# A change to a kernel

A Trainium2 kernel in raw Bass. Each change is traced through the code before it is run; then its result is given, and at the end why.

## The inputs

From the reference program:

~~~python
D_MODEL = 1024
BATCH = 1
SEQ = 512
DEPTH = 1
GRID_W = 64
CTX_LEN = 256
D_MIX = D_MODEL
EPS = 1e-6
ML_W = D_MIX // 2
ML_HEADS = 4
ML_DH = ML_W // ML_HEADS
ML_CHUNK = 64
CONV_W = 3
ML_COLS = 4 * ML_W + 4 * ML_HEADS
RW_W = D_MIX - ML_W
RW_DH = 64
RW_HEADS = RW_W // RW_DH
RW_LORA_W = 64
RW_LORA_A = 64
RW_LORA_G = 160
RW_LN_EPS = 64e-5
RW_COLS = 3 * RW_W + 2 * RW_LORA_W + 2 * RW_LORA_A + RW_LORA_G
RW_SPLITS = (RW_W, 2 * RW_W, 3 * RW_W, 3 * RW_W + 2 * RW_LORA_W, 3 * RW_W + 2 * RW_LORA_W + 2 * RW_LORA_A)
P_IN = ML_COLS + RW_COLS
N_EXPERTS = 16
EC_FACTOR = 2
D_EXPERT = 2816
kernel_name = "hybrid_mlstm_rwkv7_ecmoe_dit"
F32 = jnp.float32
_drawn_inputs = setup_inputs
def setup_inputs(seed: int = 0) -> dict:
    key = jax.random.key(seed)
    ks = iter(jax.random.split(key, 40))
    nrm = lambda shape, s: jax.random.normal(next(ks), shape, F32) * s
    L = DEPTH
    f_bias = jnp.linspace(3.0, 6.0, ML_HEADS, dtype=F32)
    zb = jnp.zeros((ML_HEADS,), F32)
    gate_base = jnp.concatenate([zb, f_bias, zb, f_bias])
    return {
        "x": nrm((BATCH, SEQ, D_MODEL), 1.0),
        "c": nrm((BATCH, D_MODEL), 1.0),
        "ctx": nrm((BATCH, CTX_LEN, D_MODEL), 1.0),
        "c_ctx": nrm((D_MODEL,), 1.0),
        "mod_w": nrm((L, D_MODEL, 6 * D_MODEL), 0.5 * D_MODEL ** -0.5),
        "mod_b": nrm((L, 6 * D_MODEL), 0.02),
        "norm1_g": 1.0 + nrm((L, D_MODEL), 0.05),
        "w_in": nrm((L, D_MODEL, P_IN), D_MODEL ** -0.5),
        "ml_conv_w": nrm((L, CONV_W, 2 * ML_W), CONV_W ** -0.5),
        "ml_conv_b": nrm((L, 2 * ML_W), 0.02),
        "ml_gate_b": gate_base + nrm((L, 4 * ML_HEADS), 0.1),
        "ml_norm_g": 1.0 + nrm((L, ML_W), 0.05),
        "rw_mu": jax.random.uniform(next(ks), (L, 2, RW_COLS), F32, 0.05, 0.45),
        "rw_w0": jnp.linspace(-6.0, 1.0, RW_W, dtype=F32) + nrm((L, 2, RW_W), 0.1),
        "rw_w_up": nrm((L, 2, RW_LORA_W, RW_W), 0.1 * RW_LORA_W ** -0.5),
        "rw_a0": nrm((L, 2, RW_W), 0.1),
        "rw_a_up": nrm((L, 2, RW_LORA_A, RW_W), 0.1 * RW_LORA_A ** -0.5),
        "rw_g_up": nrm((L, RW_LORA_G, RW_W), RW_LORA_G ** -0.5),
        "rw_k_k": 0.85 + nrm((L, RW_W), 0.05),
        "rw_k_a": 1.0 + nrm((L, RW_W), 0.05),
        "rw_r_k": nrm((L, RW_HEADS, RW_DH), 0.1),
        "rw_ln_g": 1.0 + nrm((L, RW_W), 0.05),
        "rw_ln_b": nrm((L, RW_W), 0.02),
        "w_out": nrm((L, D_MIX, D_MODEL), D_MIX ** -0.5),
        "norm2_g": 1.0 + nrm((L, D_MODEL), 0.05),
        "router_w": nrm((L, D_MODEL, N_EXPERTS), D_MODEL ** -0.5),
        "exp_w1": nrm((L, N_EXPERTS, D_MODEL, D_EXPERT), D_MODEL ** -0.5),
        "exp_w3": nrm((L, N_EXPERTS, D_MODEL, D_EXPERT), D_MODEL ** -0.5),
        "exp_w2": nrm((L, N_EXPERTS, D_EXPERT, D_MODEL), D_EXPERT ** -0.5),
        "final_g": 1.0 + nrm((D_MODEL,), 0.05),
    }
def setup_inputs(seed=0):
    import zlib
    import numpy as np
    out = dict(_drawn_inputs(seed))
    spreads = {}
    factors = {'mod_b': 3.11,
     'norm1_g': 4.067,
     'ml_conv_b': 64.0,
     'ml_norm_g': 7.904,
     'rw_w_up': 8.0,
     'rw_a0': 8.0,
     'rw_a_up': 8.0,
     'rw_k_k': 14.944,
     'rw_k_a': 4.091,
     'rw_ln_g': 7.755,
     'rw_ln_b': 64.0,
     'norm2_g': 5.322}
    for name, (base, spread) in spreads.items():
        noise = np.random.default_rng([zlib.crc32(name.encode()), seed]).standard_normal(out[name].shape)
        drawn = base * np.exp(spread * noise) if base else spread * noise
        out[name] = __import__('jax').numpy.asarray(drawn.astype(out[name].dtype))
    for name, factor in factors.items():
        out[name] = (out[name] * factor).astype(out[name].dtype)
    return out
~~~

## The kernel

This version passes the check below. Parts that the changes do not touch are left out, as marked.

~~~python
from contextlib import ExitStack
import concourse.bass as bass
from concourse import mybir
F32 = mybir.dt.float32
ALU = mybir.AluOpType
ACT = mybir.ActivationFunctionType
X = mybir.AxisListType.X
P = 128
D = 1024
KD = D // P
TL, TC = 512, 256
TT = TL + TC
NL, NC = TL // P, TC // P
GW = 64
GR = TL // GW
EPS = 1e-6
# ... lines 17 to 28 left out
VECS = {}
def _plan_vectors():
    for tile, names in enumerate((
        (("c", 8), ("c_ctx", 8), ("mod_b", 48), ("norm1_g", 8), ("norm2_g", 8), ("final_g", 8),
# ... lines 33 to 35 left out
    )):
        at = 0
        for name, n in names:
            VECS[name] = (tile, at, n)
            at += n
        assert at <= P
_plan_vectors()
class Space:
    def __init__(self, nc, ctx):
        self.nc, self.ctx, self.sems = nc, ctx, []
        ctx.callback(self.clear_sems)
    def sb(self, name, shape, dt=F32):
        return self.ctx.enter_context(self.nc.sbuf_tensor(name, shape, dt))
    def ps(self, name, shape, dt=F32):
        return self.ctx.enter_context(self.nc.psum_tensor(name, shape, dt))
# ... lines 51 to 67 left out
def front(nc, t, keep, ms, Q):
    with ExitStack() as ctx:
        m = Space(nc, ctx)
        SLOTS = 3
        ring = m.sb("w_ring", [P, SLOTS, KD * 512])
        vrow = m.sb("vec_rows", [P, 2, P])
        xt = m.sb("x_tokens", [P, NL + NC, D])
# ... lines 75 to 77 left out
        ss = m.sb("row_squares", [P, NL + NC])
        rt = m.sb("row_root", [P, NL + NC])
        rs = m.sb("row_rstd", [P, NL + NC])
        modl = m.sb("mod_latent", [P, 48])
        modc = m.sb("mod_context", [P, 16])
        s1 = m.sb("scale1", [P, 2, KD])
        bsrc = m.sb("bcast_source", [P, 44])
# ... lines 85 to 91 left out
        ps = m.ps("front_psum", [P, 8, 512])
        vec_in, x_in, gate_in, gbias_in = m.sem("vec_in"), m.sem("x_in"), m.sem("gate_in"), m.sem("gbias_in")
        ring_in = [m.sem(f"ring_in{i}") for i in range(SLOTS)]
        ring_used = m.sem("ring_used")
        vec_zero, ident_ok, vec_T, cols_ok = m.sem("vec_zero"), m.sem("ident_ok"), m.sem("vec_T"), m.sem("cols_ok")
        silu_ok, s1_ok, bsrc_ok, bT = m.sem("silu_ok"), m.sem("s1_ok"), m.sem("bsrc_ok"), m.sem("bT")
        sq_ok, root_ok, xs_ok = m.sem("sq_ok"), m.sem("root_ok"), m.sem("xs_ok")
        rstd_ok = m.sem("rstd_ok")
        xT_mm, xnl_ok, xnc_ok = m.sem("xT_mm"), m.sem("xnl_ok"), m.sem("xnc_ok")
        proj_mm, proj_out, staged = m.sem("proj_mm"), m.sem("proj_out"), m.sem("staged")
        wg_ok, dch, gch, fin, acc_done = m.sem("wg_ok"), m.sem("dve_chain"), m.sem("pool_chain"), m.sem("front_out"), m.sem("acc_done")
        act_chain = m.sem("act_chain")
        col = keep["col"]
        def cv(name, j=0, n=1):
            tile, at, _ = VECS[name]
            return col[:, tile, at + j:at + j + n]
# ... lines 108 to 125 stand in the diff
                last_of[task[2]] = i
        def has_ctx(kind, j):
            return kind in ("gate", "k") or (kind == "rw" and 4 <= j < 14)
        def two_banks(i):
            return 2 * (i % 3), 2 * (i % 3) + 1
        block = ctx.enter_context(nc.Block())
        @block.sync
        def _(sp):
            sp.wait_ge(vec_zero, 1)
            nvec = 0
            for name, (tile, at, n) in VECS.items():
                if name in ("mu_prev", "mu_next"):
                    j = 0 if name == "mu_prev" else 1
                    mu = t["rw_mu"][0, j]
                    sp.dma_start(vrow[at:at + 15, tile, :], mu[0:1920].rearrange("(r p) -> r p", p=P)).then_inc(vec_in, 16)
                    sp.dma_start(vrow[at + 15:at + 16, tile, 0:32], mu[1920:1952].rearrange("(r p) -> r p", r=1)).then_inc(vec_in, 16)
                    nvec += 2
                    continue
                src = {"c": lambda: t["c"][0], "c_ctx": lambda: t["c_ctx"], "final_g": lambda: t["final_g"]}.get(name, lambda: t[name][0])()
                if len(src.shape) == 2:
                    src = src.rearrange("a b -> (a b)")
# ... lines 147 to 165 stand in the diff
            link = Chain(g, gch)
            ident = keep["ident"]
            link(nc.gpsimd.memset(ident[:], 0.0))
# ... lines 169 to 183 stand in the diff
        @block.tensor
        def _(pe):
            ident = keep["ident"]
            pe.wait_ge(ident_ok, 1)
            pe.wait_ge(vec_in, 16 * NVEC)
            for i in range(2):
# ... lines 190 to 202 stand in the diff
                    pe.wait_ge(xnl_ok, k - 2)
                    pe.wait_ge(xnc_ok, k - 2)
                b0, b1 = two_banks(k)
                for i in range(NL + NC):
# ... lines 207 to 217 stand in the diff
                if kind == "gate":
                    pe.wait_ge(wg_ok, 2 + j)
                else:
                    pe.wait_ge(ring_in[n % SLOTS], 16 * (n // SLOTS + 1))
                if kind in "vo":
                    for k in range(KD):
                        lhs = xnl[:, k, j * P:(j + 1) * P] if j < NL else xnc[:, k, (j - NL) * P:(j - NL + 1) * P]
                        last = pe.matmul(ps[:, b0, :], lhs, slot(n)[:, k, :], start=(k == 0), stop=(k == KD - 1))
                else:
                    wsrc = wg if kind == "gate" else slot(n)
                    for k in range(KD):
                        last = pe.matmul(ps[0:w, b0, :], wsrc[:, k, c0:c0 + w], xnl[:, k, :], start=(k == 0), stop=(k == KD - 1))
                    if has_ctx(kind, j):
# ... lines 231 to 236 stand in the diff
            a.activation(csil[:, 0, :], cv("c", 0, 8), ACT.Silu)
            a.activation(csil[:, 1, :], cv("c_ctx", 0, 8), ACT.Silu).then_inc(silu_ok, 1)
            for i in range(NL + NC):
                a.wait_ge(x_in, 16 * (NL + NC))
                if i >= 1:
                    a.wait_ge(sq_ok, i)
                a.activation(junk, xt[:, i, :], ACT.Square, accum_out=ss[:, i:i + 1]).then_inc(sq_ok, 1)
            a.wait_ge(sq_ok, NL + NC)
            a.activation(rt[:], ss[:], ACT.Sqrt, scale=1.0 / D, bias=keep["eps"][:, 0:1]).then_inc(root_ok, 1)
            a.wait_ge(s1_ok, 1)
            for k in range(KD):
                a.wait_ge(xT_mm, k + 1)
                b0, b1 = two_banks(k)
                a.activation(xnc[:, k, :], ps[:, b1, 0:TC], ACT.Identity, scale=s1[:, 1, k:k + 1],
                             bias=modc[:, k:k + 1]).then_inc(xnc_ok, 1)
            nst, nac = 0, 0
            link = Chain(a, act_chain)
            for i, (kind, j, n, c0, w) in enumerate(tasks):
                b0, b1 = two_banks(i)
                if kind == "gate":
                    a.wait_ge(gbias_in, 16 * 4)
                    a.wait_ge(proj_mm, i + 1)
# ... lines 259 to 261 left out
                elif kind in "qk":
# ... lines 263 to 266 left out
                    a.wait_ge(proj_mm, i + 1)
                    s_ = nst % 3
                    last = a.activation(acc[:, s_, TC:TT], ps[:, b0, :], ACT.Identity, scale=cv("ml_conv_w", 8 + o), bias=cv("ml_conv_b", o))
                    if kind == "k":
                        last = a.activation(acc[:, s_, 0:TC], ps[:, b1, 0:TC], ACT.Identity, scale=cv("ml_conv_w", 8 + o), bias=cv("ml_conv_b", o))
# ... lines 272 to 277 left out
                elif kind == "v":
                    a.wait_ge(proj_mm, i + 1)
                    it = j + NC if j < NL else j - NL
                    a.copy(keep["mv"][:, it, :, 0:MLD], bank(ps, b0).rearrange("p (h d) -> p h d", h=MLH)).then_inc(proj_out, 1)
                elif kind == "o":
                    a.wait_ge(proj_mm, i + 1)
                    a.activation(keep["mo"][:, j, :], bank(ps, b0), ACT.Sigmoid).then_inc(proj_out, 1)
                else:
# ... lines 286 to 288 left out
                    a.wait_ge(proj_mm, i + 1)
# ... lines 290 to 293 left out
                        last = a.copy(zst[0:w, s_, 0:TC], ps[0:w, b1, 0:TC])
                    last.then_inc(proj_out, 1)
        @block.vector
        def _(v):
            link = Chain(v, dch)
            v.wait_ge(vec_T, 1)
            link(nc.vector.tensor_copy(col[:].rearrange("p a b -> p (a b)"), ps[:, 7, 0:2 * P]))
            nc.vector.tensor_copy(bsrc[:, 40:44], cv("ml_norm_g", 0, 4)).then_inc(cols_ok, 1)
            v.wait_ge(root_ok, 1)
            link(nc.vector.reciprocal(rs[:], rt[:]))
            for i in range(NL + NC):
# ... lines 305 to 328 stand in the diff
                if kind in "qk":
                    nst += 1
                    v.wait_ge(staged, nst)
                    o = 4 * (kind == "k") + j
                    segs = [(TC, bank(ps, b0), TL)] + ([(0, ps[:, b1, 0:TC], TC)] if kind == "k" else [])
                    for s0, src, n_ in segs:
                        A = acc[:, nst % 3, s0:s0 + n_]
                        link(nc.vector.scalar_tensor_tensor(A[:, 1:n_], src[:, 0:n_ - 1], cv("ml_conv_w", o), A[:, 1:n_], ALU.mult, ALU.add))
                        last = nc.vector.scalar_tensor_tensor(A[:, 0:n_ - 1], src[:, 1:n_], cv("ml_conv_w", 16 + o), A[:, 0:n_ - 1], ALU.mult, ALU.add)
                    last.then_inc(acc_done, 1)
                elif kind == "rw":
                    nac += 1
                    v.wait_ge(proj_out, i + 1)
                    dst = keep["rw"][0:w, j, :] if j < 14 else keep["rg"][0:w, j - 14, :]
                    z = zst[0:w, nac % 3, :]
                    segs = [(TC, TL, TC if j < 14 else 0)] + ([(0, TC, 0)] if has_ctx(kind, j) else [])
                    for s0, n_, d0 in segs:
                        A, Z = dst[:, d0:d0 + n_], z[:, s0:s0 + n_]
                        link(nc.vector.tensor_scalar(A, Z, shc[0:w, j:j + 1], None, ALU.mult))
                        link(nc.vector.scalar_tensor_tensor(A[:, 1:n_], Z[:, 0:n_ - 1], cv("mu_prev", j)[0:w], A[:, 1:n_], ALU.mult, ALU.add))
# ... lines 349 to 354 stand in the diff
        rows = keep["gate_rows"]
        R = 36
        tmp = m.sb("gate_tmp", [R, TT])
        ones = m.sb("gate_ones", [R, TT])
        lf = m.sb("log_f", [R, TT])
        B = m.sb("cum_log_f", [R, TT])
        A = m.sb("log_weight", [R, TT])
        M = m.sb("running_max", [R, TT])
        nM = m.sb("neg_max", [R, TL])
        mt = m.sb("stabiliser", [R, TL])
        sel = m.sb("row_select", [R, 2 * MLH, P])
        acol = m.sb("log_weight_col", [P, NC + NL, R])
        ecol = m.sb("exp_neg_stab", [P, NL, R])
        nms = m.sb("neg_max_bcast", [P, 2, 2, TL])
        W = m.sb("weights", [P, 2, 2, NC + NL, TL])
# ... lines 370 to 386 left out
        ident = keep["ident"]
        def span(d, kt):
            if kt < NC:
                return 0, TL
            j = kt - NC
            return (j * P, TL) if d == 0 else (0, (j + 1) * P)
        def reach(d, tt):
            return [kt for kt in range(NC + NL) if kt < NC or (kt - NC <= tt if d == 0 else kt - NC >= tt)]
        NK = NC + NL
        block = ctx.enter_context(nc.Block())
        @block.gpsimd
        def _(g):
# ... lines 399 to 405 left out
            for h in range(MLH):
                for kt in range(NK):
                    for d in range(2):
                        if kt < NC:
                            continue
                        g.wait_ge(e_ok, 2 * (NK * h + kt) + d + 1)
                        w = W[:, h % 2, d, kt, (kt - NC) * P:(kt - NC + 1) * P]
                        nc.gpsimd.tensor_tensor(w, w, tri[:, d, :], ALU.mult).then_inc(mask_ok, 1)
        @block.tensor
        def _(pe):
            pe.wait_ge(rows_ok, 1)
            for kt in range(NK):
                last = pe.transpose(hp[:, 0, kt * R:(kt + 1) * R], A[:, kt * P:(kt + 1) * P], ident[0:R, 0:R])
            for tt in range(NL):
                last = pe.transpose(hp[:, 1, tt * R:(tt + 1) * R], mt[:, tt * P:(tt + 1) * P], ident[0:R, 0:R])
# ... lines 421 to 426 left out
            def scores(h):
                for kt in range(NK):
# ... lines 429 to 431 left out
                    pe.matmul(st[:, n % 2, :], keep["mk"][:, h, kt * P:(kt + 1) * P] if kt < NC else
                              keep["mk"][:, h, TC + (kt - NC) * P:TC + (kt - NC + 1) * P],
# ... lines 434 to 456 left out
            for h in range(MLH):
                pe.wait_ge(norm_ok, 1)
                for tt in range(NL):
                    last = pe.transpose(hp[:, h, tt * P:(tt + 1) * P], hs[:, tt, h, :], ident[:])
                last.then_inc(out_mm, 1)
        @block.scalar
        def _(a):
# ... lines 464 to 469 left out
            for h in range(MLH):
# ... lines 471 to 475 left out
                for kt in range(NK):
                    for d in range(2):
                        a.wait_ge(d_ok, 2 * (NK * h + kt) + d + 1)
                        c0, c1 = span(d, kt)
                        w = W[:, h % 2, d, kt, c0:c1]
                        a.activation(w, w, ACT.Exp).then_inc(e_ok, 1)
            a.wait_ge(hss_ok, 1)
            a.activation(hrt[:], hss[:], ACT.Sqrt, scale=1.0 / MLD, bias=keep["eps"][:, 0:1]).then_inc(hroot_ok, 1)
        @block.vector
        def _(v):
# ... lines 486 to 489 left out
            for u in range(2 * MLH):
                r = 32 * (u // MLH) + u % MLH
                nc.vector.tensor_copy(sel[:, u, :], ident[0:R, r:r + 1].to_broadcast([R, P]))
# ... lines 493 to 497 left out
            link(nc.vector.tensor_tensor_scan(B[F_, :], ones[F_, :], lf[F_, :], 0.0, ALU.mult, ALU.add))
            link(nc.vector.tensor_tensor_scan(B[BW, TC - 1::-1], ones[BW, 0:TC], lf[BW, TC - 1::-1], 0.0, ALU.mult, ALU.add))
            link(nc.vector.tensor_tensor_scan(B[BW, TT - 1:TC - 1:-1], ones[BW, TC:TT], lf[BW, TT - 1:TC - 1:-1], B[BW, 0:1], ALU.mult, ALU.add))
# ... lines 501 to 505 left out
            nc.vector.tensor_tensor(mt[:], B[:, TC:TT], M[:, TC:TT], ALU.add).then_inc(rows_ok, 1)
            v.wait_ge(cols_mm, 1)
            link(nc.vector.tensor_copy(acol[:].rearrange("p a b -> p (a b)"), hp[:, 0, 0:NK * R]))
            v.sem_inc(acols_ok, 1)
            def exponents(h):
                for kt in range(NK):
                    for d in range(2):
                        v.wait_ge(nb_ok, 2 * h + d + 1)
                        c0, c1 = span(d, kt)
                        r = 32 * d + h
                        nc.vector.tensor_scalar(W[:, h % 2, d, kt, c0:c1], nms[:, h % 2, d, c0:c1], acol[:, kt, r:r + 1], 0.0,
                                                ALU.add, ALU.min).then_inc(d_ok, 1)
            def weights(h):
                for kt in range(NK):
                    n = NK * h + kt
                    v.wait_ge(st_mm, n + 1)
                    for d in range(2):
                        if kt < NC:
                            v.wait_ge(e_ok, 2 * n + d + 1)
                        else:
                            v.wait_ge(mask_ok, 2 * (NL * h + kt - NC) + d + 1)
                        c0, c1 = span(d, kt)
                        w = W[:, h % 2, d, kt, c0:c1]
                        nc.vector.scalar_tensor_tensor(w, st[:, n % 2, c0:c1], MLD ** -0.5, w, ALU.mult, ALU.mult).then_inc(w_ok, 1)
            def heads_out(h):
                v.wait_ge(pv_mm, h + 1)
                for d in range(2):
# ... lines 533 to 539 left out
                    for tt in range(NL):
# ... lines 541 to 544 left out
                        else:
                            last = nc.vector.scalar_tensor_tensor(hs[:, tt, h, :], num, sc, hs[:, tt, h, :], ALU.mult, ALU.add)
# ... lines 547 to 560 left out
            nc.vector.tensor_reduce(hss[:], sq[:], X, ALU.add).then_inc(hss_ok, 1)
# ... lines 562 to 566 left out
            _, at, _ = VECS["ml_norm_g"]
            for h in range(MLH):
                v.wait_ge(out_mm, h + 1)
                nc.vector.tensor_scalar(keep["mq"][:, h, :], hp[:, h, :], keep["col"][:, 0, at + h:at + h + 1], None, ALU.mult)
def rwkv(nc, t, keep):
    with ExitStack() as ctx:
        m = Space(nc, ctx)
        rw, rg, col = keep["rw"], keep["rg"], keep["col"]
# ... lines 575 to 600 left out
        PT, S, DG = Xi, C0, C1
# ... lines 602 to 607 left out
        ps = m.ps("rwkv_psum", [P, 8, 512])
# ... lines 609 to 613 left out
        ident = keep["ident"]
# ... lines 615 to 641 left out
        place = {x: n for n, x in enumerate(seq)}
        takers = {"VT": "a", "G": "v", "KT": "a", "AV": "a", "BT": "a", "XT": "a", "P": "a", "XN": "v", "ZN": "v",
                  "M3": "a", "M4": "v", "M5": "a", "S": "v"}
        def at(stage, i):
            return ps[:, place[(stage, i)] % NB, :]
        block = ctx.enter_context(nc.Block())
        @block.sync
        def _(sp):
            sp.dma_start(wup[:], t["rw_w_up"][0].rearrange("j r c -> (j r) c")).then_inc(lw_in, 16)
            sp.dma_start(aup[:], t["rw_a_up"][0].rearrange("j r c -> (j r) c")).then_inc(lw_in, 16)
            sp.dma_start(gup[:, 0, :], t["rw_g_up"][0, 0:P, :]).then_inc(lw_in, 16)
            sp.dma_start(gup[0:32, 1, :], t["rw_g_up"][0, P:160, :]).then_inc(lw_in, 16)
        @block.gpsimd
        def _(g):
# ... lines 656 to 665 left out
            for h in range(2):
# ... lines 667 to 680 left out
                link(ps_.tensor_copy(i2[hs_, :], ident[hs_, hs_]))
# ... lines 682 to 684 left out
            with g.Fori(0, PAIRS) as it:
# ... lines 686 to 692 left out
                ps_.tensor_copy(one(vs[:]), rw[:, bass.ds(it + 8, 1), :]).then_inc(sem("pair_in"), 1)
                for l in range(LV):
                    for gi, (d, q) in enumerate(groups):
# ... lines 696 to 701 left out
                        elif l >= 2:
# ... lines 703 to 714 left out
        def _(pe):
            pe.wait_ge(cst, 1)
            pe.wait_ge(tanh_ok, 1)
            with pe.Fori(0, PAIRS) as it:
                def W(name, n, cnt):
                    pe.wait_ge(sem(name), it * n + cnt)
                    pe.sem_inc(sem("passed"), 1)
# ... lines 722 to 734 left out
                for d in range(2):
                    if d == 1:
                        W("lora_out", 2, 1)
                    for j, wsl in enumerate((wus, aus)):
                        for b_, (c0, c1) in enumerate(((0, 512), (512, TT))):
                            last = pe.matmul(ps[:, 2 * j + b_, 0:c1 - c0], wsl[half(d), :], rw[half(d), 12 + j, c0:c1], start=True, stop=True)
# ... lines 741 to 745 left out
                for i in range(3):
                    claim("VT", i)
                    for c in range(4):
                        last = pe.transpose(at("VT", i)[0:L, c * P:(c + 1) * P], vs[:, (4 * i + c) * L:(4 * i + c + 1) * L], ident[:])
                    done(last, "mm_VT")
                for d in range(2):
                    W("prep", 2, d + 1)
                    for i in range(6):
# ... lines 754 to 756 left out
                        for c in range(4):
                            cc = 4 * q + c
                            last = pe.matmul(at("G", 6 * d + i)[:, c * P:c * P + w * L], BK[d][half(h), cc, :, :],
                                             KR[d][half(h), cc, 0:w, :], start=True, stop=True)
                        done(last, "mm_G")
                    for i in range(3):
                        claim("KT", 3 * d + i)
                        for c in range(4):
                            last = pe.transpose(at("KT", 3 * d + i)[0:L, c * P:(c + 1) * P], KR[d][:, 4 * i + c, 0, :], ident[:])
                        done(last, "mm_KT")
                for gi, (d, q) in enumerate(groups):
# ... lines 768 to 770 left out
                    for c in range(4):
                        for h in range(2):
                            last = pe.matmul(at("AV", gi)[half(h), c * L:(c + 1) * L], GB[d][h][half(1 - h), 4 * q + c, 0, :],
                                             SV[d][h][half(1 - h), 4 * q + c, :], start=True, stop=True)
                    done(last, "mm_AV")
                for gi, (d, q) in enumerate(groups):
                    claim("BT", gi)
                    W("bk_scaled", 2, d + 1)
                    for c in range(4):
                        last = pe.transpose(at("BT", gi)[:, c * P:(c + 1) * P], BK[d][:, 4 * q + c, :, :].rearrange("p s l -> p (s l)"), ident[:])
                    done(last, "mm_BT")
                def mm6(stage, i, d, q, lhs, rhs, n=1):
                    claim(stage, i)
                    for c in range(4):
                        for h in range(2):
                            o = at(stage, i)[half(h), c * n * L:(c + 1) * n * L]
                            last = pe.matmul(o, lhs[d][half(h), 4 * q + c, :], rhs(h, 4 * q + c), start=True, stop=True)
                    done(last, "mm_" + stage)
                for gi, (d, q) in enumerate(groups):
                    W("Z1", NG, gi + 1)
                    mm6("XT", gi, d, q, Z, lambda h, c: i2[half(h), :])
                for l in range(1, LV):
                    C = (C0, C1)[l % 2]
                    for gi, (d, q) in enumerate(groups):
# ... lines 795 to 800 left out
                    for gi, (d, q) in enumerate(groups):
# ... lines 802 to 807 left out
                for gi, (d, q) in enumerate(groups):
# ... lines 809 to 812 left out
                for gi, (d, q) in enumerate(groups):
# ... lines 814 to 817 left out
                    for c in range(4):
                        for h in range(2):
                            cc = 4 * q + c
                            last = pe.matmul(at("M4", gi)[half(h), (2 * c + w0 - 1) * L:(2 * c + 2) * L], RU[d][half(h), cc, 0, :],
# ... lines 822 to 824 left out
                    for c in range(4):
                        for h in range(2):
                            cc = 4 * q + c
                            last = pe.matmul(at("M5", gi)[half(h), c * L:(c + 1) * L], GB[d][h][:, cc, 2, :],
                                             SV[d][h][:, cc, :], start=True, stop=True)
                    done(last, "mm_M5")
                for s_ in range(CH - 1):
# ... lines 832 to 837 left out
                    for d in range(2):
                        c = order[d][s_]
                        for h in range(2):
                            last = pe.matmul(at("S", s_)[half(h), d * L:(d + 1) * L], PT[d][half(h), c, :], S[d][half(h), c, :], start=True, stop=True)
# ... lines 842 to 858 left out
        def _(a):
            a.wait_ge(cst, 1)
            a.activation(rw[:, 12, :], rw[:, 12, :], ACT.Tanh)
            a.activation(rg[:, 0, :], rg[:, 0, :], ACT.Sigmoid)
            a.activation(rg[0:32, 1, :], rg[0:32, 1, :], ACT.Sigmoid).then_inc(tanh_ok, 1)
            with a.Fori(0, PAIRS) as it:
# ... lines 865 to 871 left out
                for d in range(2):
# ... lines 873 to 875 left out
                    for j, T in enumerate((T0, T1)):
                        for b_, (c0, c1) in enumerate(((0, 512), (512, TT))):
                            last = a.activation(T[d][:, c0:c1], ps[:, 2 * j + b_, 0:c1 - c0], ACT.Sigmoid, bias=sc[:, 2 * j + d:2 * j + d + 1])
                    done(last, "lora_out")
                for d in range(2):
# ... lines 881 to 893 left out
                    if d == 0:
                        for i in range(3):
                            W("mm_VT", 3, i + 1)
                            src = at("VT", i).rearrange("p (c n) -> p c n", n=P)
                            for dd in range(2):
                                a.copy(SV[dd][0][64:P, 4 * i:4 * i + 4, :], src[0:L, :, 0:L])
                                last = a.copy(SV[dd][1][0:64, 4 * i:4 * i + 4, :], src[0:L, :, L:P])
                            done(last, "a_VT")
                for i in range(6):
                    W("mm_KT", 6, i + 1)
                    d, q = i // 3, i % 3
                    src = at("KT", i).rearrange("p (c n) -> p c n", n=P)
                    a.mul(RU[d][0:64, cs(q), 0, :], src[0:L, :, 0:L], -1.0)
                    done(a.mul(RU[d][64:P, cs(q), 0, :], src[0:L, :, L:P], -1.0), "a_KT")
                for i, (d, q) in enumerate(groups):
                    W("mm_AV", NG, i + 1)
                    done(a.mul(RU[d][:, cs(q), 1, :], at("AV", i)[:, 0:4 * L].rearrange("p (c l) -> p c l", l=L), -1.0), "a_AV")
                for i, (d, q) in enumerate(groups):
                    W("mm_BT", NG, i + 1)
                    src = at("BT", i).rearrange("p (c n) -> p c n", n=P)
# ... lines 914 to 925 left out
                for i, (d, q) in enumerate(groups):
                    W("mm_M3", NG, i + 1)
                    src = at("M3", i).rearrange("p (c n) -> p c n", n=P)
# ... lines 929 to 941 left out
        def _(v):
# ... lines 943 to 958 left out
            v.sem_inc(pcs, 1)
            v.sem_inc(sem("pass_done"), 1)
            with v.Fori(0, PAIRS) as it:
# ... lines 962 to 977 left out
                for d in range(2):
# ... lines 979 to 1005 left out
                    v.sem_inc(sem("prep_used"), 1)
                for d in range(2):
                    for i in range(6):
# ... lines 1009 to 1011 left out
                        src = at("G", 6 * d + i).rearrange("p (c s l) -> p c s l", c=4, s=2)
# ... lines 1013 to 1032 left out
                for i, (d, q) in enumerate(groups):
                    W("mm_M4", NG, i + 1)
                    src = at("M4", i).rearrange("p (c n) -> p c n", n=P)
# ... lines 1036 to 1047 left out
                        last = vv.tensor_tensor(S[d][:, n_, :], at("S", s_)[:, d * L:(d + 1) * L], RU[d][:, c, 1, :], ALU.add)
# ... lines 1049 to 1062 left out
def experts(nc, t, out, keep):
    with ExitStack() as ctx:
        m = Space(nc, ctx)
        SLOTS, OUTW = 6, 2
# ... lines 1067 to 1096 left out
        ps = m.ps("moe_psum", [P, 8, 512])
# ... lines 1098 to 1103 left out
        ident = keep["ident"]
        AHEAD = {"pe": ("gather_mm", "slot_mm", "hidT_mm", "scatter_mm"), "act": ("silu_ok", "hidT_ok", "ys_ok"), "dve": ("hid_ok", "acc_ok")}
        one_more = set(sum(AHEAD.values(), ()))
        ring_in = [m.sem(f"expert_in{i}") for i in range(SLOTS)]
        wo_in, x_in, rt_in, slot_free, out_s = sem("wo_in"), sem("x_in"), sem("router_in"), sem("slot_free"), sem("stored")
        def slot(n):
            return ring[:, (n + OUTW) % SLOTS, :]
# ... lines 1111 to 1119 left out
        index = {x: n for n, x in enumerate(loads)}
# ... lines 1121 to 1123 left out
        def _(sp):
            for i in range(OUTW):
                sp.dma_start(ring[:, i, :].rearrange("p (k n) -> p k n", k=KD), wo_v[:, :, i * 512:(i + 1) * 512]).then_inc(wo_in, 16)
            sp.dma_start(h1[:], t["x"][0].rearrange("(t p) d -> p t d", p=P)).then_inc(x_in, 16)
            sp.dma_start(rwt[:], t["router_w"][0].rearrange("(k p) e -> p k e", p=P)).then_inc(rt_in, 16)
            with sp.Fori(0, NE // 2) as it:
                for n, (kind, s_) in enumerate(loads):
                    e, j = s_ // FCH, s_ % FCH
                    w = width(j)
                    sp.wait_ge(slot_free, it * LOADS + n + 1)
                    if kind == "w2":
                        src = t["exp_w2"][0, bass.ds(it * 2 + e, 1), j * 512:j * 512 + w, :].rearrange("a (f p) n -> p (a f) n", p=P)
                        dst = slot(n)[:, 0:(w // P) * D].rearrange("p (f n) -> p f n", n=D)
                    else:
                        src = t["exp_" + kind][0, bass.ds(it * 2 + e, 1), :, j * 512:j * 512 + w].rearrange("a (k p) n -> p (a k) n", p=P)
                        dst = slot(n)[:, 0:KD * w].rearrange("p (k n) -> p k n", k=KD)
                    sp.dma_start(dst, src).then_inc(ring_in[(n + OUTW) % SLOTS], 16)
            sp.wait_ge(sem("out_ok"), NL)
            sp.dma_start(out[0].rearrange("(t p) d -> p t d", p=P), h1[:]).then_inc(out_s, 16)
            sp.wait_ge(out_s, 16)
# ... lines 1144 to 1153 left out
        def _(pe):
            pe.sem_inc(slot_free, SLOTS - OUTW)
# ... lines 1156 to 1163 left out
            for tt in range(NL):
                for hf in range(2):
                    for f in range(8):
                        src = (keep["mq"], keep["mo"])[f // 4]
# ... lines 1168 to 1190 left out
            for name in AHEAD["pe"]:
                pe.sem_inc(sem(name), 1)
            with pe.Fori(0, NE // 2) as it:
# ... lines 1194 to 1207 left out
                def up(s_):
# ... lines 1209 to 1213 left out
                    for n in (n1, n3):
                        pe.wait_ge(ring_in[(n + OUTW) % SLOTS], (it * (LOADS // SLOTS) + n // SLOTS + 1) * 16)
# ... lines 1216 to 1222 left out
                def turn(s_):
# ... lines 1224 to 1226 left out
                    pe.sem_inc(sem("passed"), 1)
# ... lines 1228 to 1230 left out
                def down(s_):
# ... lines 1232 to 1236 left out
                    pe.wait_ge(ring_in[(n + OUTW) % SLOTS], (it * (LOADS // SLOTS) + n // SLOTS + 1) * 16)
# ... lines 1238 to 1264 left out
        def _(a):
# ... lines 1266 to 1271 left out
            a.activation(small[:, 1, :], small[:, 0, :], ACT.Sqrt, scale=1.0 / D, bias=keep["eps"][:, 0:1]).then_inc(sem("root"), 1)
# ... lines 1273 to 1279 left out
            for name in AHEAD["act"]:
                a.sem_inc(sem(name), 1)
            with a.Fori(0, NE // 2) as it:
# ... lines 1283 to 1290 left out
                def silu(s_):
                    w = width(s_ % FCH)
                    pe_done = index[("w3", s_)] + 1
                    a.wait_ge(slot_free, it * LOADS + SLOTS + pe_done)
# ... lines 1295 to 1299 left out
                def turned(s_):
# ... lines 1301 to 1303 left out
                    if s_ >= FCH:
                        a.wait_ge(slot_free, it * LOADS + SLOTS + index[("w2", s_ - FCH)] + 1)
                    a.copy(hidT[:, 4 * j:4 * j + n, :], ps[:, TB, 0:n * CAP].rearrange("p (f n) -> p f n", n=CAP)).then_inc(sem("hidT_ok"), 1)
                def expert_out(e):
                    a.wait_ge(slot_free, it * LOADS + SLOTS + index[("w2", FCH * e + FCH - 1)] + 1)
# ... lines 1309 to 1325 left out
            a.activation(small[:, 6, :], small[:, 5, :], ACT.Sqrt, scale=1.0 / D, bias=keep["eps"][:, 0:1]).then_inc(sem("root"), 1)
        @block.vector
        def _(v):
# ... lines 1329 to 1343 left out
            v.wait_ge(x_in, 16)
            for tt in range(NL):
                for hf in range(2):
# ... lines 1347 to 1349 left out
                    vv.tensor_tensor(h1[:, tt, c], h1[:, tt, c], h2[:, tt, c], ALU.add).then_inc(sem("h1_ok"), 1)
            v.sem_inc(slot_free, OUTW)
            v.wait_ge(sem("root"), 1)
            link(vv.reciprocal(small[:, 2, :], small[:, 1, :]))
            for tt in range(NL):
                link(vv.scalar_tensor_tensor(h2[:, tt, :], h1[:, tt, :], small[:, 2, tt:tt + 1], bc[:, 1, :], ALU.mult, ALU.mult))
                vv.tensor_tensor(h2[:, tt, :], h2[:, tt, :], bc[:, 2, :], ALU.add).then_inc(sem("h2_ok"), 1)
# ... lines 1357 to 1363 left out
            for r in range(CAP // 8):
                src = affT if r == 0 else work
# ... lines 1366 to 1370 left out
            vv.tensor_scalar(pos[:], pos[:], -1.0, None, ALU.add).then_inc(sem("pos_ok"), 1)
# ... lines 1372 to 1379 left out
            for name in AHEAD["dve"]:
                v.sem_inc(sem(name), 1)
            with v.Fori(0, NE // 2) as it:
# ... lines 1383 to 1397 left out
                for i in range(8):
                    W("scatter_mm", 8, i + 1)
                    y = yacc[i % 2][:, i // 2, :]
                    vv.tensor_tensor(y, y, ps[:, MB[i % 3], :], ALU.add).then_inc(sem("acc_ok"), 1)
# ... lines 1402 to 1422 left out
        keep = {
            "ident": m.sb("ident", [P, P]),
            "eps": m.sb("eps", [P, 1]),
            "col": m.sb("columns", [P, 2, P]),
            "brow": m.sb("bcast_rows", [44, P]),
            "mq": m.sb("mlstm_q_then_out", [P, 4, TL]),
# ... lines 1429 to 1432 left out
            keep["rw"] = mm.sb("rwkv_in", [P, 14, TT])
# ... lines 1434 to 1460 left out
~~~

## The check

Each version is built for the chip and then run in the instruction-level simulator with its race detector on. The run must end, and the outputs must be finite and agree with the reference within bounds. A version can fail by a data race, a semaphore race, a deadlock, NaN or inf, wrong values, a read of memory that it has not written, or a refusal by the build. The simulator fills memory that was never written with NaN and refuses most reads of bytes that still belong to an earlier tile.

## Change 1, to the kernel above

~~~diff
--- before.py
+++ after.py
@@ -108,18 +108,25 @@
         mod_v = t["mod_w"][0].rearrange("(k p) n -> p k n", p=P)
         win_v = t["w_in"][0].rearrange("(k p) n -> p k n", p=P)
         RW0 = 4 * MLW + 4 * MLH
-        stream = [(mod_v, 512 * n, 512) for n in range(12)]
-        stream += [(win_v, 512 * n, 512) for n in range(4)]
-        stream += [(win_v, RW0 + 512 * n, 512) for n in range(3)] + [(win_v, RW0 + 1536, 416)]
+        MOD1, MODS, WIN = 4, 12, 8
+        win = [(win_v, 512 * n, 512) for n in range(4)]
+        win += [(win_v, RW0 + 512 * n, 512) for n in range(3)] + [(win_v, RW0 + 1536, 416)]
+        stream = [(mod_v, 512 * n, 512) for n in range(MOD1)]
+        for n in range(WIN):
+            stream += [win[n], (mod_v, 512 * (MOD1 + n), 512)]
+        def mod_at(n):
+            return n if n < MOD1 else MOD1 + 2 * (n - MOD1) + 1
+        def win_at(n):
+            return MOD1 + 2 * n
         def slot(n):
             return ring[:, n % SLOTS, :].rearrange("p (k n) -> p k n", k=KD)
         tasks = [("gate", 0, None, 0, 36), ("gate", 1, None, 0, 36)]
-        tasks += [("q", j, 12, 128 * j, P) for j in range(4)]
-        tasks += [("k", j, 13, 128 * j, P) for j in range(4)]
-        tasks += [("v", j, 14, 0, 512) for j in range(NL + NC)]
-        tasks += [("o", j, 15, 0, 512) for j in range(NL)]
-        tasks += [("rw", j, 16 + j // 4, 128 * (j % 4), P) for j in range(14)]
-        tasks += [("rw", 14, 19, 256, P), ("rw", 15, 19, 384, 32)]
+        tasks += [("q", j, win_at(0), 128 * j, P) for j in range(4)]
+        tasks += [("k", j, win_at(1), 128 * j, P) for j in range(4)]
+        tasks += [("v", j, win_at(2), 0, 512) for j in range(NL + NC)]
+        tasks += [("o", j, win_at(3), 0, 512) for j in range(NL)]
+        tasks += [("rw", j, win_at(4 + j // 4), 128 * (j % 4), P) for j in range(14)]
+        tasks += [("rw", 14, win_at(7), 256, P), ("rw", 15, win_at(7), 384, 32)]
         last_of = {}
         for i, task in enumerate(tasks):
             if task[2] is not None:
@@ -147,19 +154,24 @@
                 sp.dma_start(vrow[at:at + n, tile, :], src.rearrange("(r p) -> r p", p=P)).then_inc(vec_in, 16)
                 nvec += 1
             assert nvec == NVEC
+            def load(n):
+                src, c0, w = stream[n]
+                old = n - SLOTS
+                if old in last_of:
+                    sp.wait_ge(proj_mm, last_of[old] + 1)
+                elif old >= 0:
+                    sp.wait_ge(ring_used, [mod_at(c) for c in range(MODS)].index(old) + 1)
+                sp.dma_start(slot(n)[:, :, 0:w], src[:, :, c0:c0 + w]).then_inc(ring_in[n % SLOTS], 16)
+            for n in range(SLOTS):
+                load(n)
             sp.dma_start(wgi[:, :, :], win_v[:, :, 4 * MLW:RW0]).then_inc(gate_in, 16)
             sp.wait_ge(wg_ok, 1)
             gbv = t["ml_gate_b"][0].rearrange("(d g h o) -> d g h o", d=2, g=2, o=1)
             for d_ in range(2):
                 for g_ in range(2):
                     sp.dma_start(gb[32 * d_:32 * d_ + 4, g_:g_ + 1], gbv[d_, g_]).then_inc(gbias_in, 16)
-            for n, (src, c0, w) in enumerate(stream):
-                old = n - SLOTS
-                if 0 <= old < 12:
-                    sp.wait_ge(ring_used, old + 1)
-                elif old >= 12:
-                    sp.wait_ge(proj_mm, last_of[old] + 1)
-                sp.dma_start(slot(n)[:, :, 0:w], src[:, :, c0:c0 + w]).then_inc(ring_in[n % SLOTS], 16)
+            for n in range(SLOTS, len(stream)):
+                load(n)
         @block.gpsimd
         def _(g):
             nc.gpsimd.memset(vrow[:], 0.0).then_inc(vec_zero, 1)
@@ -169,15 +181,15 @@
             nc.gpsimd.affine_select(out=ident[:], in_=ident[:], compare_op=ALU.not_equal, fill=1.0, base=0,
                                     pattern=[[-1, P]], channel_multiplier=1).then_inc(ident_ok, 1)
             nc.gpsimd.memset(gb[:], 0.0).then_inc(wg_ok, 1)
+            for i in range(NL + NC):
+                src = t["x"][0, i * P:(i + 1) * P, :] if i < NL else t["ctx"][0, (i - NL) * P:(i - NL + 1) * P, :]
+                g.dma_start(xt[:, i, :], src).then_inc(x_in, 16)
             nc.gpsimd.memset(keep["mv"][:, :, :, MLD:MLD + 1], 1.0)
             nc.gpsimd.memset(keep["eps"][:], EPS)
             link(nc.gpsimd.memset(wg[:], 0.0))
             g.wait_ge(gate_in, 16)
             nc.gpsimd.tensor_copy(wg[:, :, 0:4], wgi[:, :, 0:4])
             nc.gpsimd.tensor_copy(wg[:, :, 32:36], wgi[:, :, 8:12]).then_inc(wg_ok, 1)
-            for i in range(NL + NC):
-                src = t["x"][0, i * P:(i + 1) * P, :] if i < NL else t["ctx"][0, (i - NL) * P:(i - NL + 1) * P, :]
-                g.dma_start(xt[:, i, :], src).then_inc(x_in, 16)
             g.wait_ge(proj_mm, 1)
             nc.gpsimd.tensor_copy(wg[:, :, 0:4], wgi[:, :, 4:8])
             nc.gpsimd.tensor_copy(wg[:, :, 32:36], wgi[:, :, 12:16]).then_inc(wg_ok, 1)
@@ -190,13 +202,17 @@
                 last = pe.transpose(ps[:, 7, i * P:(i + 1) * P], vrow[:, i, :], ident[:])
             last.then_inc(vec_T, 1)
             pe.wait_ge(silu_ok, 1)
-            for n in range(12):
+            def modulation(c):
+                n = mod_at(c)
+                b, at = (6, 4 * c) if c < MOD1 else (7, 4 * (c - MOD1))
                 pe.wait_ge(ring_in[n % SLOTS], 16 * (n // SLOTS + 1))
                 for j in range(4):
                     for k in range(KD):
-                        last = pe.matmul(ps[:, 6, 2 * (4 * n + j):2 * (4 * n + j) + 2], slot(n)[:, k, j * P:(j + 1) * P],
+                        last = pe.matmul(ps[:, b, 2 * (at + j):2 * (at + j) + 2], slot(n)[:, k, j * P:(j + 1) * P],
                                          csil[:, :, k], start=(k == 0), stop=(k == KD - 1))
                 last.then_inc(ring_used, 1)
+            for c in range(MOD1):
+                modulation(c)
             for k in range(KD):
                 pe.wait_ge(xs_ok, NL + NC)
                 if k >= 3:
@@ -207,11 +223,13 @@
                     dst = ps[:, b0, i * P:(i + 1) * P] if i < NL else ps[:, b1, (i - NL) * P:(i - NL + 1) * P]
                     last = pe.transpose(dst, xt[:, i, k * P:(k + 1) * P], ident[:])
                 last.then_inc(xT_mm, 1)
-            pe.wait_ge(bsrc_ok, 1)
-            pe.transpose(ps[0:44, 7, 0:P], bsrc[:, :], ident[:]).then_inc(bT, 1)
             pe.wait_ge(xnl_ok, KD)
             pe.wait_ge(xnc_ok, KD)
+            late = MOD1
             for i, (kind, j, n, c0, w) in enumerate(tasks):
+                if n is not None and i == last_of[n]:
+                    modulation(late)
+                    late += 1
                 if i >= 3:
                     pe.wait_ge(proj_out, i - 2)
                 b0, b1 = two_banks(i)
@@ -231,6 +249,8 @@
                         for k in range(KD):
                             last = pe.matmul(ps[0:w, b1, 0:TC], wsrc[:, k, c0:c0 + w], xnc[:, k, :], start=(k == 0), stop=(k == KD - 1))
                 last.then_inc(proj_mm, 1)
+            pe.wait_ge(bsrc_ok, 1)
+            pe.transpose(ps[0:44, 6, 0:P], bsrc[:, :], ident[:]).then_inc(bT, 1)
         @block.scalar
         def _(a):
             a.wait_ge(cols_ok, 1)
@@ -305,24 +325,18 @@
                 nc.vector.tensor_scalar(xt[:, i, :], xt[:, i, :], rs[:, i:i + 1], None, ALU.mult).then_inc(xs_ok, 1)
             link(nc.vector.tensor_tensor(shc[:], cv("mu_prev", 0, 16), cv("mu_next", 0, 16), ALU.add))
             link(nc.vector.tensor_scalar(shc[:], shc[:], -1.0, 1.0, ALU.mult, ALU.add))
-            v.wait_ge(ring_used, 12)
-            modp = ps[:, 6, 0:96].rearrange("p (j s) -> p j s", s=2)
-            link(nc.vector.tensor_tensor(modl[:], modp[:, :, 0], cv("mod_b", 0, 48), ALU.add))
-            link(nc.vector.tensor_tensor(modc[:], modp[:, 0:16, 1], cv("mod_b", 0, 16), ALU.add))
+            v.wait_ge(ring_used, MOD1)
+            modp = ps[:, 6, 0:8 * MOD1].rearrange("p (j s) -> p j s", s=2)
+            link(nc.vector.tensor_tensor(modl[:, 0:16], modp[:, :, 0], cv("mod_b", 0, 16), ALU.add))
+            link(nc.vector.tensor_tensor(modc[:], modp[:, :, 1], cv("mod_b", 0, 16), ALU.add))
             link(nc.vector.scalar_tensor_tensor(s1[:, 0, :], modl[:, 8:16], 1.0, cv("norm1_g", 0, 8), ALU.add, ALU.mult))
             link(nc.vector.scalar_tensor_tensor(s1[:, 1, :], modc[:, 8:16], 1.0, cv("norm1_g", 0, 8), ALU.add, ALU.mult))
-            nc.vector.tensor_copy(bsrc[:, 0:8], modl[:, 16:24]).then_inc(s1_ok, 1)
-            nc.vector.scalar_tensor_tensor(bsrc[:, 8:16], modl[:, 32:40], 1.0, cv("norm2_g", 0, 8), ALU.add, ALU.mult)
-            nc.vector.tensor_copy(bsrc[:, 16:24], modl[:, 24:32])
-            nc.vector.tensor_copy(bsrc[:, 24:32], modl[:, 40:48])
-            nc.vector.tensor_copy(bsrc[:, 32:40], cv("final_g", 0, 8)).then_inc(bsrc_ok, 1)
+            v.sem_inc(s1_ok, 1)
             for k in range(KD):
                 v.wait_ge(xT_mm, k + 1)
                 b0, b1 = two_banks(k)
                 nc.vector.tensor_scalar(xnl[:, k, :], bank(ps, b0), s1[:, 0, k:k + 1], modl[:, k:k + 1],
                                         ALU.mult, ALU.add).then_inc(xnl_ok, 1)
-            v.wait_ge(bT, 1)
-            nc.vector.tensor_copy(keep["brow"][:], ps[0:44, 7, 0:P])
             nst, nac = 0, 0
             for i, (kind, j, n, c0, w) in enumerate(tasks):
                 b0, b1 = two_banks(i)
@@ -349,6 +363,16 @@
                         last = nc.vector.scalar_tensor_tensor(A[:, 0:n_ - 1], Z[:, 1:n_], cv("mu_next", j)[0:w], A[:, 0:n_ - 1], ALU.mult, ALU.add)
                     last.then_inc(fin, 1)
                     v.wait_ge(fin, nac)
+            v.wait_ge(ring_used, MODS)
+            modp = ps[:, 7, 0:8 * (MODS - MOD1)].rearrange("p (j s) -> p j s", s=2)
+            link(nc.vector.tensor_tensor(modl[:, 16:48], modp[:, :, 0], cv("mod_b", 16, 32), ALU.add))
+            nc.vector.tensor_copy(bsrc[:, 0:8], modl[:, 16:24])
+            nc.vector.scalar_tensor_tensor(bsrc[:, 8:16], modl[:, 32:40], 1.0, cv("norm2_g", 0, 8), ALU.add, ALU.mult)
+            nc.vector.tensor_copy(bsrc[:, 16:24], modl[:, 24:32])
+            nc.vector.tensor_copy(bsrc[:, 24:32], modl[:, 40:48])
+            nc.vector.tensor_copy(bsrc[:, 32:40], cv("final_g", 0, 8)).then_inc(bsrc_ok, 1)
+            v.wait_ge(bT, 1)
+            nc.vector.tensor_copy(keep["brow"][:], ps[0:44, 6, 0:P])
 def mlstm(nc, t, keep):
     with ExitStack() as ctx:
         m = Space(nc, ctx)
~~~

### Trace

1. The hunks in the diff's order.
 - Stream and tasks: `stream` becomes 4 modulation chunks, then 8 pairs (w_in, mod). `mod_at` and `win_at` give the indices, and task tuples carry `win_at(..)`. Touches `ring` indices and `last_of`.
 - `block.sync`: `load(n)`, with three loads before the gate DMA and the rest after. Touches `ring_in`, `ring_used`, `proj_mm`.
 - `block.gpsimd`: the six x/ctx DMAs into `xt` (`x_in`) move from after the `wg` copies to just after `memset(gb)`. They now precede the `mv`, `eps` and `wg` memsets.
 - `block.tensor`: `modulation(c)` writes bank 6 for c<4 and bank 7 for the rest. The late ones run before the last task of each w_in chunk. The `bsrc` transpose moves to the end and into bank 6.
 - `block.vector`: the first modulation part waits `ring_used` 4, and `v.sem_inc(s1_ok, 1)` replaces an attached increment. The late part, `bsrc` and `brow` move to the end.

2. Indices. `mod_at`: 0,1,2,3, then c=4→5, 5→7, up to 11→19. `win_at`: 4,6,...,18. Tasks: gates 0-1, q 2-5, k 6-9, v 10-15, o 16-19, rw 20-35. `last_of` = {4:5, 6:9, 8:15, 10:19, 12:23, 14:27, 16:31, 18:35}. Eight keys meet eight late chunks, so `late` runs 4 to 11 and `ring_used` reaches 12 = MODS. The w_in columns keep their old chunks (q is chunk 0, rw 14 and 15 chunk 7 at 256 and 384). These agree.

3. Can the ring deadlock? Loads 0-2 wait for nothing. Load 3 waits `ring_used` 1, load 4 waits 2, load 5 waits 3, load 6 waits 4. Load 7 has old=4 and waits `proj_mm` 6. Load 8 has old=5 and waits `ring_used` 5.
 On PE, task 5 is preceded by `modulation(4)`, which wants `ring_in[2]` at 32 from load 5, already allowed. It raises `ring_used` to 5, and task 5 raises `proj_mm` to 6, freeing load 7. `modulation(5)` (index 7, slot 1, wait 48) comes before task 9, after that release.
 Middle: load 13 (old=10) waits `proj_mm` 20, and `modulation(8)` (index 13) precedes task 23. Last: load 18 (old=15, c=9) waits `ring_used` 10, given before task 27. Load 19 (old=16) waits `proj_mm` 32, given by task 31, and `modulation(11)` precedes task 35. No cycle.

4. Can two loads share a `ring_in` count in flight? Load n+3 waits for PE's consumption of n, and PE waited for the full count of n first. The Trainium skill's DMA page warns about two DMAs in flight on one semaphore; here one slot never has two. Closed.

5. Does the early issue of three loads ahead of `wgi` stall anything? `sp.wait_ge(wg_ok, 1)` is met by `memset(gb)`, which waits only on the GpSimd chain. The gate tasks need `wg_ok` 2 and 3, from the copy after `gate_in` and the one after `proj_mm` 1. Both are still reached.

6. Banks. Early modulation writes bank 6 columns 0 to 31, and DVE reads `ps[:, 6, 0:32]` after `ring_used` 4. PE meanwhile writes banks 0-5 for transposes. Late chunks: at=0..28, columns 0 to 63 of bank 7, read as 0:64 after `ring_used` 12.
 Was bank 7's earlier content taken? The `col` copy reads bank 7 columns 0:256. It precedes `cols_ok`, ACT waits for that and raises `silu_ok`, and PE waits for `silu_ok` before any modulation. While DVE reads bank 7 at the end, PE runs task 35 in bank 4 and then waits `bsrc_ok`. The final transpose goes to bank 6, last read long before `bsrc_ok`. `start=(k == 0)` clears written-bits over the bank, but each 8-step group ends before the next begins, so finished sums keep their data.

7. Shapes. `modl[:, 0:16]` from 16 pairs, `modc` 16 wide from `modp[:, :, 1]`, and `modl[:, 16:48]` from 32 pairs with `cv("mod_b", 16, 32)`. The two readers in the middle use `modl[:, k]`, k<8, and `s1`, all written earlier. The final brow copy reads 44 rows by 128, equal to `brow`.

8. `v.sem_inc(s1_ok, 1)` is not attached to an engine instruction. Is `s1` complete by then? It follows `link(...)` on the second `s1` write. `Chain` is left out; `link(...acol...)` followed by `v.sem_inc(acols_ok, 1)` shows the same use, consistent with a wait inside `link`. No failure is shown.

9. Moved x DMAs. What used to hang on their position? Before, the queue ran `memset(keep["eps"][:], EPS)`, then `link(memset(wg))`, then `g.wait_ge(gate_in, 16)`, the copies, and then the DMAs on `x_in`. ACT's wait `a.wait_ge(x_in, 16 * (NL + NC))` therefore also stood behind the eps memset. Now the DMAs are issued before `memset(keep["mv"]...)` and `memset(keep["eps"][:], EPS)`, so `x_in` reaching 96 says nothing about either.

10. Who reads `eps`? ACT: `a.activation(rt[:], ss[:], ACT.Sqrt, scale=1.0 / D, bias=keep["eps"][:, 0:1])`. Its waits up to there are `cols_ok` 1, `x_in` 96 and `sq_ok` 1 to 6. `sq_ok` is ACT's own. `cols_ok` comes from DVE after `vec_T`; `vec_T` comes from PE after `ident_ok` and `vec_in`; `vec_in` comes from SP DMAs after `vec_zero`. On GpSimd `vec_zero` and `ident_ok` both precede the eps memset.
 The later GpSimd signals are the chain semaphore of the `wg` memset and `wg_ok` 2 and 3. PE waits for `wg_ok` 2 only at its first gate task, after `xs_ok`, which depends on `root_ok` from this very Sqrt. ACT waits for `s1_ok` only after the Sqrt. No path leads from the eps memset to the Sqrt's read of `eps`. The engines run unsynchronised, so this is an unordered write and read of the same SBUF bytes.

11. Does timing rescue it? The memset would normally end well before six tiles of x arrive, so the value read would probably be right and not NaN. A race detector judges by order, not by arrival. `mv` is different: the memset writes column MLD, ACT writes 0:MLD, and the readers are in a later block.

12. Weighing. Ring order, banks, shapes and counts close in steps 2 to 7. One fault stands: the write of `keep["eps"]` on GpSimd and its read by ACT's Sqrt lost the edge that the position of the x DMAs had given. It exists on every schedule. The forecast is a data race on `eps`, found in the first block.

Verdict before the run: it fails with a data race (chance of passing: 6 in 100).

### Result

The version failed with a data race.

~~~text
RaceCondition: Single-core race (core 0)
READ(eps) without proper synchronization with prior op WRITE(eps) which is Pool instruction #17, but this READ is only synchronized with Pool instructions through #8.
Prior Instruction I-132 :  PL Memset out=[dt.float32@eps_set:[[1, 128], [1, 1]]] mode=Const constant=897988541 
Current Instruction I-1122 : ACT Activation wait:S[sq_ok]>=6 out=[dt.float32@row_root_set:[[6, 128], [1, 6]]] in=[dt.float32@row_squares_set:[[6, 128], [1, 6]], dt.float32@eps_set:[[1, 128], [1, 1]], 0.0009765625, 0] func=ActivationFunctionType.Sqrt  update:S[root_ok]++1
~~~

## Trying a fix

Step 10 found it: the write of `eps` is Pool #17, the READ is I-1122, and #8 is how far that READ is synchronized. The moved `x_in` DMAs set it off. A completed eps memset must precede their issue; a linked one there keeps the loads early.

~~~diff
--- before.py
+++ after.py
@@ -182,9 +182,9 @@
                                     pattern=[[-1, P]], channel_multiplier=1).then_inc(ident_ok, 1)
             nc.gpsimd.memset(gb[:], 0.0).then_inc(wg_ok, 1)
+            link(nc.gpsimd.memset(keep["eps"][:], EPS))
             for i in range(NL + NC):
                 src = t["x"][0, i * P:(i + 1) * P, :] if i < NL else t["ctx"][0, (i - NL) * P:(i - NL + 1) * P, :]
                 g.dma_start(xt[:, i, :], src).then_inc(x_in, 16)
             nc.gpsimd.memset(keep["mv"][:, :, :, MLD:MLD + 1], 1.0)
-            nc.gpsimd.memset(keep["eps"][:], EPS)
             link(nc.gpsimd.memset(wg[:], 0.0))
             g.wait_ge(gate_in, 16)
~~~

The linked memset likely waits for its own completion on `gch` before GpSimd issues the x DMAs, so ACT's wait for `x_in` at 96 again covers `eps`, as the linked `wg` memset did before. The wait needs nothing from another engine, so no deadlock follows, and no space or bank changes. The `mv` memset keeps to column MLD, which ACT does not write. The remaining risk is a fault later than the Sqrt, in the late modulation or in left-out lines, which the first error hid. Chance of passing: 88 in 100.

The patched version passed the check.

The pass confirms the cause and cures the fault: Pool finishes the eps memset before it issues the x DMAs, though not run on a chip. That rests on `link`, whose body is left out, as the forecast's "likely" admits. The cause's "must precede their issue" is too strong: an increment on the eps memset that ACT waits for before its Sqrt would likely do too.

## Why change 1 failed

A read on another engine needs a synchronization path from the write that it depends on; the message reports that this READ is synchronized with Pool only through #8. Before the change the path ran through the linked `wg` memset, which followed the eps memset on Pool and stood ahead of the x DMAs. The Trainium skill's architecture page calls unsynchronised access to the same memory a real hazard, so a chip could read a stale `eps`.

The trace in hindsight. The forecast was right. Step 10 decided it by walking every ACT wait back to Pool, after step 9 saw what the moved DMAs had carried; both hold.

One sentence of step 6 is false, without effect on the forecast: PE does not run task 35 while DVE reads bank 7 at the end. DVE's loop first waits `proj_out` 36, which ACT raises only after `proj_mm` 36, so task 35 is already finished. Step 7 also leaves out that ACT's reader takes its bias from `modc`, which is written before `s1_ok` as well.

Recounted: 16 × 6 = 96 for `x_in`; `last_of[16]` = 31, so load 19 waits `proj_mm` 32; `modulation(8)` is index 13, before task 23; task 35 uses bank 4.

Step 8 rests on `Chain`, which is left out, and step 11's timing remark is a guess that no run shows. The patched version keeps the ring order, the banks and `v.sem_inc(s1_ok, 1)` and passes, which shows, for the simulator only, that the matters of steps 3 to 8 hide no failure.

To carry over. When DMAs move up an issuing engine's queue, list the writes they used to follow. For each, check that its readers on other engines still have a semaphore path, since a wait on those DMAs may have been the only one.
